# A change to a kernel

A Trainium2 kernel in raw Bass. Each change is traced through the code before it is run; then its result is given, and at the end why.

## The inputs

From the reference program:

~~~python
D_MODEL = 1024
BATCH = 1
SEQ = 256
DEPTH = 2
CHUNK = 64
HEAD_DIM = 64
SWA_HEADS = 8
SWA_KV_HEADS = 2
SWA_GROUP = SWA_HEADS // SWA_KV_HEADS
SWA_WINDOW = 128
SWA_WIN_CHUNKS = (SWA_WINDOW + CHUNK - 1) // CHUNK
RWKV_HEADS = 4
RWKV_W_RANK = 64
RWKV_A_RANK = 64
RWKV_G_RANK = 128
RWKV_GN_EPS = 64e-5
FOX_HEADS = 4
FOX_BLOCK = 128
DSA_HEADS = 4
IDX_HEADS = 4
IDX_DIM = 64
DSA_TOPK_MAX = 256
DSA_BLOCK = 128
D_FF = 2816
N_EXPERTS = 8
TOP_K = 2
D_FF_EXPERT = 1408
N_DENSE = (DEPTH + 1) // 2
N_MOE = DEPTH // 2
N_BRANCHES = 4
DN_ALPHA = (2 * DEPTH) ** 0.25
DN_BETA = (8 * DEPTH) ** -0.25
LN_EPS = 1e-5
ATTN_SCALE = HEAD_DIM ** -0.5
IDX_SCALE = IDX_DIM ** -0.5
IDX_W_SCALE = IDX_HEADS ** -0.5
SWA_Q = SWA_HEADS * HEAD_DIM
SWA_KV = SWA_KV_HEADS * HEAD_DIM
RWKV_W = RWKV_HEADS * HEAD_DIM
FOX_W = FOX_HEADS * HEAD_DIM
DSA_W = DSA_HEADS * HEAD_DIM
MIX_WIDTHS = (SWA_Q, RWKV_W, FOX_W, DSA_W)
MIX_WIDTH = SWA_Q + RWKV_W + FOX_W + DSA_W
D_IN = sum(IN_GROUPS)
def setup_inputs(seed=0):
    out = dict(first_inputs(seed))
    for name, value in second_inputs(seed + 1).items():
        if name != "x":
            out[name + "_2"] = value
    return out
def setup_inputs(seed=0):
    import zlib
    import numpy as np
    out = dict(_drawn_inputs(seed))
    spreads = {}
    factors = {'swa_sinks': 8.0,
     'rwkv_w_up': 7.309,
     'rwkv_a0': 6.648,
     'rwkv_k_k': 7.495,
     'rwkv_k_a': 3.299,
     'rwkv_gn_g': 4.112,
     'rwkv_gn_b': 6.802,
     'gate_bias': 3.128,
     'router_b': 3.87,
     'norm_mem_q_2': 8.0,
     'norm_mem_kv_2': 8.0,
     'ev_q_gain_2': 8.0,
     'ev_k_gain_2': 8.0,
     'ev_b_s_2': 4.086,
     'ev_ln_g_2': 5.612,
     'ev_ln_b_2': 8.0,
     'od_b_g_2': 8.0,
     'od_o_gain_2': 3.782,
     'xa_q_gain_2': 8.0,
     'xa_k_gain_2': 8.0}
    for name, (base, spread) in spreads.items():
        noise = np.random.default_rng([zlib.crc32(name.encode()), seed]).standard_normal(out[name].shape)
        drawn = base * np.exp(spread * noise) if base else spread * noise
        out[name] = jnp.asarray(drawn.astype(out[name].dtype))
    for name, factor in factors.items():
        out[name] = (out[name] * factor).astype(out[name].dtype)
    return out
~~~

## The kernel

This version passes the check below. Parts that the changes do not touch are left out, as marked.

~~~python
import numpy as np
import concourse.bass as bass
from concourse import mybir
from contextlib import ExitStack
P = 128
S = 256
NT = S // P
D = 1024
KT = D // P
HD = 64
DEPTH = 2
CH = 64
# ... lines 13 to 37 left out
for _l in range(DEPTH):
    for _name, _n in (("mu", 8), ("w0", 2), ("a0", 2), ("k_k", 2), ("k_a", 2), ("r_k", 2), ("gn_g", 2), ("gn_b", 2),
# ... lines 40 to 216 left out
def program(nc, a, out):
# ... lines 218 to 221 left out
    with ctx:
# ... lines 223 to 225 left out
        def sem(name):
            if name not in sems:
                sems[name] = ctx.enter_context(nc.semaphore(name))
            return sems[name]
# ... lines 230 to 251 left out
        OT = sb("OT", [P, 10, S])
# ... lines 253 to 291 left out
        def col(name, n=0):
            return COL[:, _AT[name] + n:_AT[name] + n + 1]
# ... lines 294 to 323 left out
        GG = wk(6784, 512).rearrange("p (f n) -> p f n", f=2)
        YT = wk(1024, 512).rearrange("p (f n) -> p f n", f=2)
# ... lines 326 to 331 left out
        E = [wk(3584 + 512 * n, 512) for n in range(4)] + [smx[:, 0:512], smx[:, 512:1024]] \
            + [wk(5632 + 512 * n, 512) for n in range(2)]
        REL = OT[:, 0:4, :]
        SCORE = OT[:, 8:10, :]
# ... lines 336 to 350 left out
        MEM = OT[:, 0:8, :].rearrange("p (t x) n -> p t (x n)", t=NT)
# ... lines 352 to 378 left out
        def part(flat, u):
# ... lines 380 to 385 left out
        def raw(u):
            n = RAW_AT[u]
            return part(RAW[:, n, :] if n < RING else XRAW[:, n - RING, :], u)
        def wlo(u):
            n = RAW_AT[u]
            return part(WL[:, n, :] if n < RING else XWL[:, n - RING, :], u)
        def whi(u):
            n = HIGH_AT[u]
            return part(WH[:, n, :] if n < HALF else XWH[:, n - HALF, :], u)
# ... lines 395 to 507 left out
            def expert(b, e):
                u0 = U0["moe"] + len(EXP_UNITS) * b
                w1, w3 = (a[n][0].rearrange("e (k p) n -> p (e k) n", p=P) for n in ("exp_w1", "exp_w3"))
                w2 = a["exp_w2"][0].rearrange("e (k p) n -> p (e k) n", p=P)
                n_up = ET if b < DENSE else N_EUP
                for i in range(n_up):
                    u = u0 + i
                    free(u)
                    n = PLACES[u][1] // 2
                    k0, nk = (4 * (i % 2), 4) if PLACES[u][0] == "half" else (0, KT)
                    c0 = P * i if b < DENSE else 2 * P * (i // 2)
                    for at, w in ((0, w1), (n, w3)):
                        put(u, raw(u)[:, :, at:at + n], w[:, bass.ds(e * KT + k0, nk), c0:c0 + n])
                for i, kn in enumerate(EXP_DOWN):
                    u = u0 + n_up + i
                    free(u)
                    for x in range(2):
                        if kn == 1:
                            put(u, raw(u)[:, :, x * 512:(x + 1) * 512], w2[:, bass.ds(e * ET + 2 * i, 1), x * 512:(x + 1) * 512])
                        else:
                            put(u, raw(u)[:, x:x + 1, :], w2[:, bass.ds(e * ET + 2 * i + x, 1), :])
            def simple(stage, parts, w_out, out_rows=(0, 2, 4, 6)):
                u = U0[stage]
                for w, blocks in parts:
                    for i in blocks:
                        free(u)
                        cols(u, w, 256 * i)
                        u += 1
                for r0 in out_rows:
                    free(u)
                    rows(u, tiled(w_out), r0)
                    u += 1
            mix(0)
            ffn("ffn0", a["ffn_w1"][0], 0, a["ffn_w3"][0], 0, a["ffn_w2"][0])
            mix(1)
            sp.wait_ge(sem("merge_taken"), 16 * DEPTH)
            sp.wait_ge(sem("routing"), 2)
            for j in range(NEXP):
                expert(j, sp.value_load(IDS[0:1, j:j + 1], min_val=0, max_val=NEXP - 1))
            simple("ev", [(a["ev_w_in_2"][0], EV_COLS), (a["xa_w_kv_2"][0], range(N_KV))], a["ev_w_out_2"][0], EV_ROWS)
            for L in range(DEPTH):
                if L == 1:
                    simple("gla", [(a["od_w_in_2"][0], GLA_COLS), (a["xa_w_kv_2"][1], range(N_KV))], a["od_w_out_2"][0])
                simple(f"xa{L}", [(a["xa_w_q_2"][L], range(4)), (a["xa_w_kv_2"][L], (6, 7))], a["xa_w_out_2"][L])
                ffn(f"ffn{L + 1}", a["ffn_w_gu_2"][L], 0, a["ffn_w_gu_2"][L], DFF, a["ffn_w_down_2"][L])
            for t in range(NT):
                sp.wait_ge(sem("x_final"), t + 1)
                sp.dma_start(out.rearrange("(t p) n -> p t n", p=P)[:, t, :], X[:, t, :]).then_inc(sem("x_out"), 16)
            sp.wait_ge(sem("x_out"), 32)
        @block.gpsimd
        def _(pool):
            def lora(L):
                if L:
                    pool.wait_ge(sem("lora_out"), 3 * L)
                pool.dma_start(LORA[0:64, 0:256], a["rwkv_w_up"][L]).then_inc(sem("lora_loaded"), 16)
                pool.dma_start(LORA[64:128, 0:256], a["rwkv_a_up"][L]).then_inc(sem("lora_loaded"), 16)
                pool.dma_start(LORA[:, 256:512], a["rwkv_g_up"][L]).then_inc(sem("lora_loaded"), 16)
            def rows(name, L, k):
                pool.dma_start(ROWS[:, 0:D], a["ln_g"][L, k:k + 1, :].rearrange("a n -> (a n)").partition_broadcast(P))\
                    .then_inc(sem("rows_loaded"), 16)
                pool.dma_start(ROWS[:, D:2 * D],
                               a["ln_b"][L, k:k + 1, :].rearrange("a n -> (a n)").partition_broadcast(P))\
                    .then_inc(sem("rows_loaded"), 16)
            for L in range(DEPTH):
                lora(L)
                if L == 0:
                    pool.dma_start(RW[:, :, :], a["router_w"][0].rearrange("(k p) n -> p k n", p=P))\
                        .then_inc(sem("small_in"), 16)
                    pool.dma_start(G1[:, :, :], a["od_w_g1_2"][0].rearrange("(k p) n -> p k n", p=P))\
# ... lines 577 to 583 stand in the diff
                    pool.wait_ge(sem("merge_taken"), 16 * L + k + 5)
                    if k > 1:
                        pool.wait_ge(sem("merge_added"), 10 * L + min(k - 1, 8))
                    acc = MRG[:, 2 * fp:2 * fp + 2, :]
                    nc.gpsimd.tensor_tensor(acc, MTMP[:, k % 4, :, :], acc, ALU.add)\
                        .then_inc(sem("merge_added"), 1)
                if L == 0:
                    pool.wait_ge(sem("normed"), 2)
                    rows("ffn", L, 1)
            pool.dma_start(MEM[:, :, :], a["mem_2"].rearrange("(t p) n -> p t n", p=P)).then_inc(sem("mem_loaded"), 16)
            for t in range(NT):
                pool.dma_start(POSI[:, t:t + 1], a["positions_2"].rearrange("b (t p) -> t p b", p=P)[t])\
                    .then_inc(sem("pos_loaded"), 16)
            at = _AT["inv_freq"]
            pool.dma_start(INV, a["cols"][0:8, at:at + 1].rearrange("p a -> (p a)").partition_broadcast(P), allow_slow_non_contiguous=True)\
                .then_inc(sem("pos_loaded"), 16)
            pool.wait_ge(sem("gemm_done"), used_value(U0["moe"] + DENSE * len(DENSE_UNITS) - 1))
            rows("ffn", 1, 1)
            pool.wait_ge(sem("normed"), pass_value("ln_moe", 1))
            for dst, src in ((ROWS[:, 0:1024], a["ev_b_s_2"][0]), (ROWS[:, 1024:1536], a["ev_ln_g_2"][0]),
                             (ROWS[:, 1536:2048], a["ev_ln_b_2"][0])):
                pool.dma_start(dst, src.rearrange("g n -> (g n)").partition_broadcast(P))\
                    .then_inc(sem("gm_loaded"), 16)
            pool.dma_start(wk(2048, 1024).rearrange("p (g j) -> p g j", g=8),
                           a["ev_w_s_2"][0].rearrange("g i j -> i g j")).then_inc(sem("gm_loaded"), 16)
            pool.dma_start(LORA[0:16, :], a["od_w_g2_2"][0]).then_inc(sem("gm_loaded"), 16)
        @block.tensor
        def _(pe):
            mm = nc.tensor.matmul
            fences = [0]
            XT, OTS, HID = (XTH, XTL), (OTH, OTL), (HIDH, HIDL)
            OT8S, OTWS = (OTH, OT8L), (OTWH, OTWL)
            def fence(ins):
                fences[0] += 1
                ins.then_inc(sem("row_tile_fence"), 1)
                pe.wait_ge(sem("row_tile_fence"), fences[0])
            def high_in(u, more=0):
                pe.wait_ge(sem("wh_ready"), split_value(u) + more)
            def low_in(u, more=0):
                pe.wait_ge(sem("wl_ready"), split_value(u) + more)
            def transposed(name, src, t):
                if name in PASS_NO:
                    pe.wait_ge(sem("normed"), pass_value(name, t))
                for k in range(KT):
                    last = nc.tensor.transpose(bank[2 + 2 * t + k // 4][:, (k % 4) * P:(k % 4 + 1) * P],
                                               src[:, t, k * P:(k + 1) * P], ident)
                    if k % 4 == 3:
                        last.then_inc(sem("xt_psum"), 1)
            def high_part(name, t, k):
                if k % 4 == 0:
                    pe.wait_ge(sem("xth_ready"), 4 * NORM_NO[name] + 2 * t + k // 4 + 1)
            def low_part(name, t, k):
                if k % 4 == 0:
                    pe.wait_ge(sem("xt_ready"), 4 * NORM_NO[name] + 2 * t + k // 4 + 1)
            def bank_free(stage, i):
                if ACT0[stage] + i - 1 > 0:
                    pe.wait_ge(sem("proj_taken"), ACT0[stage] + i - 1)
            def columns(dst, u, ks, c, src, k0=0, more=0):
                wh, wl = whi(u), wlo(u)
                n = len(ks)
                for i, x in enumerate(src):
                    for j, k in enumerate(ks):
                        mm(dst, wh[:, k, c:c + P], x[:, k0 + j, :], start=(i == 0 and j == 0), stop=False)
                low_in(u, more)
                for j, k in enumerate(ks):
                    last = mm(dst, wl[:, k, c:c + P], src[0][:, k0 + j, :], start=False, stop=(j == n - 1))
                return last
            def feat(stage, u, i):
                high_in(u)
# ... lines 653 to 845 left out
                    pe.wait_ge(sem("ctx_taken"), n)
# ... lines 847 to 850 left out
                last.then_inc(sem("ctx_psum"), 1)
# ... lines 852 to 877 left out
                pe.wait_ge(sem("ctx_taken"), n)
# ... lines 879 to 882 left out
                last.then_inc(sem("ctx_psum"), 1)
            def mix(L):
# ... lines 885 to 910 left out
                mm(bank[5][:, :], bones, E[5], start=True, stop=True).then_inc(sem("kk_sum"), 1)
# ... lines 912 to 915 left out
                mm(bank[5][:, :], bones, E[5], start=True, stop=True).then_inc(sem("rkr_sum"), 1)
# ... lines 917 to 1080 left out
                mm(bank[6][:, :], bones, YT.rearrange("p f n -> p (f n)"), start=True, stop=True)\
                    .then_inc(sem("gn_sum"), 1)
                def beside(i):
                    if i == 1:
                        pe.wait_ge(sem("gn_square"), L + 1)
                        mm(bank[7][:, :], bones, E[0], start=True, stop=True).then_inc(sem("gn_var"), 1)
# ... lines 1087 to 1092 left out
                pe.wait_ge(sem("ctx_taken"), UNITS[stage][0] + len(UNITS[stage][1]))
# ... lines 1094 to 1393 left out
                def step(i):
                    if i < 8:
                        if i % 2 == 0:
                            pe.wait_ge(sem("q_ready"), 4 * L + i // 2 + 1)
                        scores(n0 + i, units[i])
                    if i < 4:
                        for _ in range(XA_FILL[i]):
                            next(pieces)
                    if i == 1:
                        queries_turned(3)
                    if 2 <= i < 10:
                        turn(n0 + i - 2, units[i - 2])
                    if i >= 3:
                        if i == 7:
                            pe.wait_ge(sem("proj_taken"), ACT0[stage] + 2)
                        context(n0 + i - 3, units[i - 3])
# ... lines 1410 to 1496 left out
        def _(act):
            av = nc.scalar.activation
            chain = [0]
            def step(ins):
                chain[0] += 1
                ins.then_inc(sem("act_step"), 1)
                act.wait_ge(sem("act_step"), chain[0])
            def xt_out(name, t, gain=None):
                tt = slice(t * P, (t + 1) * P)
                for b in range(2):
# ... lines 1507 to 1510 left out
                    else:
                        for i in range(4):
                            last = av(XTH[:, 4 * b + i, tt], src[:, i, :], ACT.Copy, scale=col(gain, 4 * b + i))
# ... lines 1514 to 1522 left out
            def ot_high(pieces, n_ctx=None, dst=OTH):
                if n_ctx is not None:
                    act.wait_ge(sem("ctx_taken"), n_ctx)
                for lo, hi in pieces:
                    av(dst[:, lo:hi, :], OT[:, lo:hi, :], ACT.Copy).then_inc(sem("ot_high"), 1)
# ... lines 1528 to 1530 left out
            def memory_high(L):
                for k in range(KT):
                    last = av(MT[L][0][:, k, :], MTN[:, k, :], ACT.Copy, scale=col(f"norm_kv{L}", k))
# ... lines 1534 to 1550 left out
            def key_roots(L):
                av(TINY[:, 40:48], TINY[:, 32:40], ACT.Sqrt, scale=1.0 / 256, bias=col("eps_rms")).then_inc(sem("k_root"), 1)
            def keys_out(L):
                act.wait_ge(sem("kt_psum"), L + 1)
                for h in range(4):
                    for e in range(2):
                        last = av(F[:, 16 + 2 * h + e, :], half(K_BANKS[h])[:, e, :], ACT.Copy, scale=col(f"xk_gain{L}", e))
# ... lines 1558 to 1581 left out
                    act.wait_ge(sem("ctx_psum"), n)
                av(PT[:, :, 0:w], half(PT_BANK)[:, :, 0:w], ACT.Copy).then_inc(sem("pt_ready"), 1)
            def pair_ctx_out(n, unit):
                _, _, _, o0 = pair_at(*unit)
                t = unit[2]
                act.wait_ge(sem("ctx_psum"), n + 1)
                av(OT[:, o0, t * P:(t + 1) * P], bank[CTX_BANK][:, 0:P], ACT.Copy).then_inc(sem("ctx_taken"), 1)
# ... lines 1589 to 1595 left out
                act.wait_ge(sem("ctx_psum"), n - 1)
                av(PT[:, n % 2, :], half(0)[:, 0, :], ACT.Copy).then_inc(sem("pt_ready"), 1)
            def ctx_out(n, unit):
                _, h, t = unit
                act.wait_ge(sem("ctx_psum"), n + 1)
                av(OT[:, 2 * h:2 * h + 2, t * P:(t + 1) * P], bank[1][:, 0:S].rearrange("p (e n) -> p e n", e=2), ACT.Copy)\
                    .then_inc(sem("ctx_taken"), 1)
# ... lines 1603 to 1615 left out
            def mix(L):
# ... lines 1617 to 1626 left out
                for i, (c0, dest) in enumerate(FEATS):
# ... lines 1628 to 1642 left out
                    if i == 5:
                        if L == 0:
                            act.wait_ge(sem("params_in"), 48)
                        act.wait_ge(sem("lora_out"), 3 * L + 1)
                        for m in range(2):
                            last = av(E[0][:, m * S:(m + 1) * S], half(2)[:, m, :], ACT.Sigmoid, bias=col(f"w0{L}", m))
                        last.then_inc(sem("lora_taken"), 1)
                        act.wait_ge(sem("lora_out"), 3 * L + 2)
                        for m in range(2):
                            last = av(E[2][:, m * S:(m + 1) * S], half(3)[:, m, :], ACT.Sigmoid, bias=col(f"a0{L}", m))
                        last.then_inc(sem("lora_taken"), 1)
                        act.wait_ge(sem("lora_out"), 3 * L + 3)
                        av(GG, half(4), ACT.Copy).then_inc(sem("lora_taken"), 1)
                    if i == 6:
                        act.wait_ge(sem("kk_sum"), L + 1)
                        av(E[5], bank[5][:, :], ACT.Sqrt, bias=col("eps_kk")).then_inc(sem("kk_root"), 1)
                    if i == 7:
                        act.wait_ge(sem("scan_ready"), L + 1)
                        av(E[3], E[1], ACT.Exp)
                        av(E[4], E[1], ACT.Exp, scale=-1.0)
                        av(E[6], E[6], ACT.Exp).then_inc(sem("exps_ready"), 1)
                ahead(u0 + N_FEATS)
                for w in range(3):
                    act.wait_ge(sem("tok_psum"), 3 * L + w + 1)
                    av(TOK[:, w, :, :], half(2 + w), ACT.Copy).then_inc(sem("tok_ready"), 1)
                ahead(u0 + N_FEATS + 1)
                proj(stage, N_FEATS, [(TM[:, t, :], bank[6 + t][:, 0:TM_COLS], ACT.Copy, None) for t in range(NT)], 1)
                ahead(u0 + N_PROJ)
                def gates(slot):
                    for j in GATES_DONE[slot]:
                        i = N_TAKEN + j
                        fn = ACT.Sigmoid if j < RAW_GATE else ACT.Identity
                        proj(stage, i, [(G[:, 2 * j + e, :], half(i % 2)[:, e, :], fn, col(f"gate{L}", 2 * j + e))
                                        for e in range(2)], 1)
                        if j < N_GATES - 1:
                            ahead(u0 + N_PROJ + j + 1)
                act.wait_ge(sem("foxz_ready"), L + 1)
                z = TINY[:, 40:48]
                step(av(TINY[:, 48:56], z, ACT.Abs))
                step(av(TINY[:, 48:56], TINY[:, 48:56], ACT.Exp, scale=-1.0))
                av(TINY[:, 48:56], TINY[:, 48:56], ACT.Ln, bias=1.0).then_inc(sem("foxl_ready"), 1)
                if L == 0:
                    act.wait_ge(sem("small_in"), 32)
                    av(RWH[:, :, :], RW[:, :, :], ACT.Copy).then_inc(sem("small_high"), 1)
                    av(G1H[:, :, :], G1[:, :, :], ACT.Copy).then_inc(sem("small_high"), 1)
                for slot in ("gram0", "gram1", "t0"):
                    gates(slot)
                for lv in range(1, 6):
                    for g in range(2):
                        act.wait_ge(sem("t1_psum"), 12 * L + 2 * lv + g + 1)
                        if lv > 1:
                            act.wait_ge(sem("xu_psum"), 10 * L + 2 * lv - 3 + g)
                        av(T1[:, 4 * g:4 * g + 4, :], bank[2 + g][:, 0:4 * CH].rearrange("p (i n) -> p i n", i=4), ACT.Copy)\
                            .then_inc(sem("t1_ready"), 1)
                    gates(f"t{lv}")
                    gates(f"x{lv}")
                for c in range(NCH):
                    gates(f"r{c}")
                    act.wait_ge(sem("y_psum"), NCH * L + c + 1)
                    av(YT[:, :, c * CH:(c + 1) * CH], bank[4][:, 0:2 * CH].rearrange("p (f n) -> p f n", f=2), ACT.Copy)\
                        .then_inc(sem("y_taken"), 1)
                    if c < 3:
                        gates(f"s{c}")
                    if c in (1, 3):
                        act.wait_ge(sem("idx_scores"), 2 * L + c // 2 + 1)
                        if c == 3:
                            act.wait_ge(sem("idx_acc"), 2 * L + 1)
                        av(REL[:, 0:2, :], half(6), ACT.Relu, scale=HD ** -0.5)
                        av(REL[:, 2:4, :], half(7), ACT.Relu, scale=HD ** -0.5).then_inc(sem("idx_relu"), 1)
                gates(f"s{NCH - 1}")
                n0 = UNITS[stage][0]
                def beside(i):
                    if i == 1:
                        act.wait_ge(sem("gn_var"), L + 1)
                        av(E[1], bank[7][:, :], ACT.Sqrt, scale=1.0 / HD, bias=col("eps_gn")).then_inc(sem("gn_root"), 1)
                    if i == 11:
                        ot_high([(0, 4)], n0 + 8)
                def behind(i):
                    if i < 17:
# ... lines 1722 to 1727 stand in the diff
                    lo = max(8 * br, 2 * RAW_GATE)
                    raw_g = G[:, lo:8 * br + 8, :]
                    av(raw_g, raw_g, ACT.Sigmoid).then_inc(sem("gates_open"), 1)
                opened(1)
                ahead(u + 1)
                opened(2)
                ahead(u + 2)
                opened(3)
                for n in range(3, 6):
                    ahead(u + n)
                def mrg_high(fp):
                    if fp < 2:
                        act.wait_ge(sem("merged"), 2 * L + fp + 1)
                    else:
                        act.wait_ge(sem("merge_added"), 10 * L + 7 + fp)
                    av(XTH[:, 2 * fp:2 * fp + 2, :], MRG[:, 2 * fp:2 * fp + 2, :], ACT.Copy).then_inc(sem("mrg_high"), 1)
                mrg_high(0)
                mrg_high(1)
                ahead(u + 6)
                mrg_high(2)
                mrg_high(3)
                for n in range(7, 9):
                    ahead(u + n)
            def root(name, t):
                centred = name in ("ffn0", "mix1", "moe", "ln_moe")
                if name == "ev":
                    act.wait_ge(sem("normed"), pass_value("ln_moe", t))
                else:
                    act.wait_ge(sem("summed"), NT * SUM_NO[name] + t + 1)
                if centred:
                    sq = av(SQ, X[:, t, :], ACT.Square, bias=TINY[:, 124 + t:125 + t], accum_out=TINY[:, 64 + t:65 + t])
                else:
                    sq = av(SQ if name == "ev" else XN[:, t, :], X[:, t, :], ACT.Square, accum_out=TINY[:, 64 + t:65 + t])
                step(sq)
                av(TINY[:, 66 + t:67 + t], TINY[:, 64 + t:65 + t], ACT.Sqrt, scale=1.0 / D,
                   bias=col("eps_ln" if centred else "eps_rms")).then_inc(sem("root_ready"), 1)
            def opening(names, u, gain=None):
                av(TINY[:, 78:79], col("eps_rms"), ACT.Sqrt)
                for name in names:
                    root(name, 0)
                split_high(u)
                xt_out(names[-1], 0, gain)
                split_high(u + 1)
                for name in names:
                    root(name, 1)
                xt_out(names[-1], 1, gain)
            def tokens_high(t):
                act.wait_ge(sem("normed"), pass_value("moe", t))
                av(XKH[:, t, :], X[:, t, :], ACT.Copy).then_inc(sem("tokens_high"), 1)
            def lows(bk, job, more=0):
                act.wait_ge(sem("gemm_done"), job + 1 + more)
                for e in range(2):
                    last = av(UPS[:, bk, e, :], half(UP_BANKS[bk][e])[:, 1, :], ACT.Copy)
                last.then_inc(sem("lows_out"), 1)
            def silu(bk, n, more=0):
                act.wait_ge(sem("sum_ready"), n + 1 + more)
                av(SIL[:, bk, :], UPS[:, bk, 0, :], ACT.Silu).then_inc(sem("silu_ready"), 1)
            def ffn(stage):
                u0, h0, job = U0[stage], H0[stage], JOB0[stage]
                with act.Fori(0, FT // RING) as r:
                    for i in range(RING):
                        lows(i % 2, job + i, RING * r)
                        ahead(u0 + i + 1, 2 * 16 * r, RING * r)
                        silu(i % 2, h0 + i, RING * r)
                for i in range(FT // RING * RING, FT):
                    lows(i % 2, job + i)
                    ahead(u0 + i + 1)
                    silu(i % 2, h0 + i)
                for i in range(1, FT // 2 - 1):
                    ahead(u0 + FT + i)
            def moe():
# ... lines 1799 to 1827 left out
                av(TINY[:, 78:79], col("eps_rms"), ACT.Sqrt)
# ... lines 1829 to 1836 left out
                av(TINY[:, 74:76], TINY[:, 72:74], ACT.Sqrt, scale=1.0 / D, bias=col("eps_rms"))\
# ... lines 1838 to 1865 left out
                for b in range(NBLK):
                    for n in range(len(EXP_UNITS)):
# ... lines 1868 to 1885 left out
                        if n == 13 and b == 2:
# ... lines 1887 to 1889 left out
                            av(COS, COS, ACT.Sin, scale=-1.0, bias=col("half_pi")).then_inc(sem("rope_table"), 1)
# ... lines 1891 to 1894 left out
                av(TINY[:, 78:79], col("eps_rms"), ACT.Sqrt)
# ... lines 1896 to 1904 left out
            def ev():
# ... lines 1906 to 1912 left out
                av(TINY[:, 160:192], TINY[:, 128:160], ACT.Sqrt, scale=1.0 / HD, bias=col("eps_rms"))\
# ... lines 1914 to 1927 left out
                av(TINY[:, 96:112], TINY[:, 80:96], ACT.Sqrt, scale=1.0 / HD, bias=col("eps_rms"))\
# ... lines 1929 to 1949 left out
            def xa(L):
# ... lines 1951 to 1954 left out
                def query_roots(i):
# ... lines 1956 to 1961 left out
                    av(TINY[:, at + 8:at + 10], TINY[:, at:at + 2], ACT.Sqrt, scale=1.0 / S, bias=col("eps_rms"))\
                        .then_inc(sem("q_root"), 1)
                def queries_out(i):
                    act.wait_ge(sem("qt_psum"), 4 * L + i + 1)
                    for e in range(2):
                        last = av(F[:, 2 * i + e, :], half(2 + i % 2)[:, e, :], ACT.Copy, scale=col(f"xq_gain{L}", e))
# ... lines 1968 to 1997 left out
            def gla():
# ... lines 1999 to 2008 left out
                for h in range(4):
                    last = av(GB[:, h * S:(h + 1) * S], half(2 + h // 2)[:, h % 2, :], ACT.Identity, bias=col("b_g", h))
# ... lines 2011 to 2038 left out
                def out_roots(t):
# ... lines 2040 to 2044 left out
                    av(TINY[:, 136 + 4 * t:140 + 4 * t], TINY[:, 128 + 4 * t:132 + 4 * t], ACT.Sqrt, scale=1.0 / S,
                       bias=col("eps_rms")).then_inc(sem("go_root"), 1)
                def out_high(t):
                    act.wait_ge(sem("gla_done"), t + 1)
                    for lo, hi in PAIRS:
                        av(OTH[:, lo:hi, t * P:(t + 1) * P], OT[:, lo:hi, t * P:(t + 1) * P], ACT.Copy)\
# ... lines 2051 to 2086 left out
        def _(dve):
# ... lines 2088 to 2090 left out
            def step(ins):
                chain[0] += 1
                ins.then_inc(sem("dve_step"), 1)
                dve.wait_ge(sem("dve_step"), chain[0])
            def signal(ins, name):
                made[name] = made.get(name, 0) + 1
                ins.then_inc(sem(name), 1)
                dve.wait_ge(sem(name), made[name])
# ... lines 2099 to 2105 left out
            def xt_low(name, t, gain=None):
                tt = slice(t * P, (t + 1) * P)
                for b in range(2):
# ... lines 2109 to 2113 left out
                    else:
                        for i in range(4):
                            last = stt(XTL[:, 4 * b + i, tt], src[:, i, :], col(gain, 4 * b + i),
                                       XTH[:, 4 * b + i, tt].bitcast(fp32), ALU.mult, ALU.subtract)
                    last.then_inc(sem("xt_ready"), 1)
            def ot_low(stage, n, pieces, high=OTH, dst=OTL):
                for lo, hi in pieces:
                    n += 1
                    dve.wait_ge(sem("ot_high"), OT0[stage] + n)
                    v.tensor_tensor(dst[:, lo:hi, :], OT[:, lo:hi, :], high[:, lo:hi, :].bitcast(fp32), ALU.subtract)\
                        .then_inc(sem("ot_low"), 1)
            PAIRS = [(2 * i, 2 * i + 2) for i in range(4)]
            def memory_low(L):
                for j in range(4):
                    dve.wait_ge(sem("mth_ready"), 4 * L + j + 1)
                    for k in (2 * j, 2 * j + 1):
                        last = stt(MT[L][1][:, k, :], MTN[:, k, :], col(f"norm_kv{L}", k), MT[L][0][:, k, :].bitcast(fp32),
                                   ALU.mult, ALU.subtract)
                    last.then_inc(sem("mt_ready"), 1)
            def keys_scaled(L):
                dve.wait_ge(sem("k_root"), L + 1)
                step(v.reciprocal(TINY[:, 48:56], TINY[:, 40:48]))
# ... lines 2136 to 2157 left out
            def pair_normalised(n, unit):
# ... lines 2159 to 2164 left out
                step(v.reciprocal(ri, rs))
# ... lines 2166 to 2182 left out
            def normalised(n, unit):
# ... lines 2184 to 2186 left out
                step(v.reciprocal(ri, rs))
                signal(v.tensor_scalar(SMX[:, n % 4, :], SMX[:, n % 4, :], ri, None, ALU.mult), "probs_ready")
            def mix(L):
# ... lines 2190 to 2208 left out
                for m in range(8):
                    last = stt(F[:, F_R + m, :], DT[:, m, :], col(f"mu{L}", m), F[:, F_R + m, :], ALU.mult, ALU.add)
                signal(last, "shift_done")
                for m in range(2):
                    last = v.tensor_scalar(cols(E[7], m * S, S), F[:, F_K + m, :], col(f"k_k{L}", m), None, ALU.mult)
                step(last)
                signal(v.tensor_tensor(E[5], E[7], E[7], ALU.mult), "kk_square")
                low(u0 + 6)
                dve.wait_ge(sem("lora_taken"), 3 * L + 1)
                step(v.tensor_scalar(E[0], E[0], -float(np.exp(-0.5)), None, ALU.mult))
                step(v.tensor_tensor_scan(E[1], keep, E[0], 0.0, ALU.mult, ALU.add))
                signal(v.tensor_tensor(E[6], E[1], E[0], ALU.subtract), "scan_ready")
                low(u0 + 7)
                dve.wait_ge(sem("lora_taken"), 3 * L + 2)
                for m in range(2):
                    last = v.tensor_scalar(cols(E[0], m * S, S), cols(E[2], m * S, S), -1.0, col(f"k_a{L}", m),
                                           ALU.add, ALU.mult)
                step(last)
                for m in range(2):
                    last = stt(F[:, F_K + m, :], cols(E[0], m * S, S), 1.0, F[:, F_K + m, :], ALU.add, ALU.mult)
                step(last)
                dve.wait_ge(sem("kk_root"), L + 1)
                step(v.reciprocal(E[5], E[5]))
                step(v.tensor_tensor(E[7], E[7], E[5], ALU.mult))
                low(u0 + 8)
                for m in range(2):
                    last = stt(cols(E[5], m * S, S), F[:, F_R + m, :], col(f"r_k{L}", m), F[:, F_K + m, :],
# ... lines 2236 to 2241 left out
                for f in range(2):
                    stt(AR[:, f, :, 0, :], tiles(cols(E[7], f * S, S)), -1.0, tiles(cols(E[6], f * S, S)), ALU.mult, ALU.mult)
                    v.tensor_tensor(AR[:, f, :, 1, :], tiles(F[:, F_R + f, :]), tiles(cols(E[3], f * S, S)), ALU.mult)
                v.tensor_copy(TINY[:, 112:120].rearrange("p (x o) -> p x o", o=1),
                              E[3].rearrange("p (x n) -> p x n", n=CH)[:, :, CH - 1:CH])
                two = lambda x: x.rearrange("p (f n) -> p f n", f=2)
                v.tensor_tensor(BKT[:, 1, :, :], F[:, F_K:F_K + 2, :], two(E[4]), ALU.mult)
                step(v.tensor_tensor(E[1], E[7], E[2], ALU.mult))
                signal(v.tensor_tensor(BKT[:, 0, :, :], two(E[1]), two(E[4]), ALU.mult), "rwkv_factors")
                low(u0 + 10)
                dve.wait_ge(sem("rkr_sum"), L + 1)
                signal(v.tensor_tensor(OT[:, 6:8, :], half(5), F[:, F_V:F_V + 2, :], ALU.mult), "bonus_taken")
# ... lines 2254 to 2301 left out
                for lv in range(1, 6):
                    if lv < 5:
                        for g in range(2):
                            dve.wait_ge(sem("t1_psum"), 12 * L + 2 * lv + g + 1)
                            ins = level(lv + 1, g)
                        step(ins)
                    for g in range(2):
                        i = slice(4 * g, 4 * g + 4)
                        dve.wait_ge(sem("xu_psum"), 10 * L + 2 * lv - 1 + g)
                        if lv < 5:
                            v.tensor_tensor(XI[:, i, :], quad(4 + g), XI[:, i, :], ALU.add)
                        ins = v.tensor_tensor(XIT[:, i, :], quad(6 + g), XIT[:, i, :], ALU.add)
                        if lv < 5:
                            signal(ins, "lm_ready")
                    if lv == 5:
                        signal(ins, "inverse_ready")
                        signal(v.memset(STB[0], 0.0), "state_ready")
                    gates_low(f"t{lv}")
                    gates_low(f"x{lv}")
                def index_scores(t):
                    dve.wait_ge(sem("idx_relu"), 2 * L + t + 1)
                    step(v.tensor_scalar(SCORE[:, t, :], REL[:, 0, :], iw[:, t, 0:1], None, ALU.mult))
                    for h in range(1, 4):
                        ins = stt(SCORE[:, t, :], REL[:, 2 * (h % 2) + h // 2, :], iw[:, t, h:h + 1], SCORE[:, t, :],
                                  ALU.mult, ALU.add)
                        if h < 3:
                            step(ins)
                    signal(ins, "idx_acc")
                for c in range(NCH):
                    n = NCH * L + c
                    tc = slice(CH * (c % 2), CH * (c % 2) + CH)
                    dve.wait_ge(sem("r1_psum"), n + 1)
                    signal(v.tensor_copy(R1[tc, :], bank[2][tc, 0:256]), "r1_ready")
                    for f in range(2):
                        ins = v.tensor_scalar(STW[:, f, :], STB[c % 2][:, f, :], TINY[:, 112 + 4 * f + c:113 + 4 * f + c],
                                              None, ALU.mult)
                    step(ins)
                    dve.wait_ge(sem("sa_psum"), n + 1)
                    signal(v.tensor_copy(SA[tc, :], bank[3][tc, 0:256]), "sa_ready")
                    dve.wait_ge(sem("st_psum"), n + 1)
                    for f in range(2):
                        ins = stt(STB[(c + 1) % 2][:, f, :], bank[5][:, f * HD:(f + 1) * HD],
                                  TINY[:, 112 + 4 * f + c:113 + 4 * f + c], STW[:, f, :], ALU.mult, ALU.add)
                    signal(ins, "state_ready")
                    gates_low(f"r{c}")
                    gates_low(f"s{c}")
                    if c == 0:
                        dve.wait_ge(sem("foxc_psum"), L + 1)
                        signal(v.tensor_scalar(C8[0:4, :], bank[7][0:4, 0:S], 1.0 / SCORE_SCALE["fox"], None, ALU.mult),
                               "c8_ready")
                    if c == 2:
                        index_scores(0)
                def select(r):
                    t = r // (TOPK // 8)
                    best = TINY[:, 72:80]
                    step(v.max(out=best, in_=SCORE[:, t, :]))
                    step(v.match_replace(out=SCORE[:, t, :], in_to_replace=best, in_values=SCORE[:, t, :],
                                         imm_value=TAKEN))
                yt = YT.rearrange("p f n -> p (f n)")
                def beside(i):
                    gates_low(f"a{i}")
                    if i == 16:
                        for j in GATES_DONE["a16"]:
                            low(gates + j + 2)
                    if i == 0:
                        dve.wait_ge(sem("gn_sum"), L + 1)
                        dve.wait_ge(sem("y_taken"), NCH * (L + 1))
                        step(stt(yt, bank[6][:, :], -1.0 / HD, yt, ALU.mult, ALU.add))
# ... lines 2370 to 2385 stand in the diff
                    if i == 11:
                        step(v.tensor_scalar(SEL[:, :, :], SCORE, -2e30, NEG, ALU.is_ge, ALU.mult))
                        ot_low(stage, 0, [(0, 4)])
                attention(stage, beside)
                ot_low(stage, 1, [(4, 10)])
                u = gates + N_GATES
                j = 0
                def mrg_low(fp):
                    pair = slice(2 * fp, 2 * fp + 2)
                    dve.wait_ge(sem("mrg_high"), 4 * L + fp + 1)
                    v.tensor_tensor(XTL[:, pair, :], MRG[:, pair, :], XTH[:, pair, :].bitcast(fp32), ALU.subtract)\
                        .then_inc(sem("mrg_low"), 1)
                for _, _, parts in BRANCHES:
                    for c in range(2):
                        if u == gates + N_GATES + 5:
                            mrg_low(0)
                            mrg_low(1)
                        if u > gates + N_GATES:
                            low(u + 1)
                        for br, _, _, _ in parts:
                            if c == 0 and 4 * br + 3 >= RAW_GATE:
                                dve.wait_ge(sem("gates_open"), OPENED * (L + 1) - 3 + br)
                            for fp in (2 * c, 2 * c + 1):
                                dve.wait_ge(sem("gemm_done"), used_value(gates + N_GATES - 1) + j + 1)
                                g = G[:, 8 * br + 2 * fp:8 * br + 2 * fp + 2, :]
                                acc = MRG[:, 2 * fp:2 * fp + 2, :]
                                if br == 0:
                                    signal(v.tensor_tensor(acc, g, half(MERGE_BANKS[j % 4]), ALU.mult), "merge_taken")
                                else:
                                    if j >= 8:
                                        dve.wait_ge(sem("merge_added"), 10 * L + j - 7)
                                    signal(v.tensor_tensor(MTMP[:, j % 4, :, :], g, half(MERGE_BANKS[j % 4]), ALU.mult), "merge_taken")
                                    if br == 3 and fp < 2:
                                        dve.wait_ge(sem("merge_added"), 10 * L + fp + 3)
                                        v.tensor_tensor(acc, MTMP[:, j % 4, :, :], acc, ALU.add).then_inc(sem("merged"), 1)
                                j += 1
                        u += 1
                low(u + 1)
                mrg_low(2)
                mrg_low(3)
                for i in range(1, 3):
                    low(u + i + 1)
            def product_done(stage, t):
                if t == 0:
                    dve.wait_ge(sem("front_done"), FRONT0[stage] + 1)
                elif stage == "moe":
                    dve.wait_ge(sem("moe_out"), 1)
                else:
                    dve.wait_ge(sem("gemm_done"), used_value(STAGE_END[stage] - 1))
            def layer_norm(k, stage, name, u):
                sums = TINY[:, 120:124].rearrange("p (t h) -> p t h", t=NT)
                def added(t):
                    product_done(stage, t)
                    for h in range(2):
                        hc = slice(h * 512, (h + 1) * 512)
                        y = bank[2 + 2 * t + h][:, :]
                        ins = stt(X[:, t, hc], X[:, t, hc], ALPHA, y, ALU.mult, ALU.add, accum_out=sums[:, t, h:h + 1])
                    step(ins)
                    signal(v.tensor_scalar(TINY[:, 124 + t:125 + t], sums[:, t, 0:1], sums[:, t, 1:2], -1.0 / D,
                                           ALU.add, ALU.mult), "summed")
                def centred(t):
                    step(stt(XN[:, t, :], X[:, t, :], TINY[:, 124 + t:125 + t], ROWS[:, 0:D], ALU.add, ALU.mult))
                def scaled_up(t):
                    dve.wait_ge(sem("root_ready"), pass_value(name, t))
                    step(v.reciprocal(TINY[:, 68 + t:69 + t], TINY[:, 66 + t:67 + t]))
                    signal(stt(X[:, t, :], XN[:, t, :], TINY[:, 68 + t:69 + t], ROWS[:, D:2 * D], ALU.mult, ALU.add), "normed")
                added(0)
                dve.wait_ge(sem("rows_loaded"), 32 * (k + 1))
# ... lines 2454 to 2463 left out
            def moe_norm(t):
# ... lines 2465 to 2477 left out
                step(v.reciprocal(TINY[:, 68 + t:69 + t], TINY[:, 66 + t:67 + t]))
# ... lines 2479 to 2481 left out
                step(v.reciprocal(TINY[:, 68 + t:69 + t], TINY[:, 66 + t:67 + t]))
# ... lines 2483 to 2493 left out
            def normed(name, t):
                dve.wait_ge(sem("root_ready"), pass_value(name, t))
                step(v.reciprocal(TINY[:, 68 + t:69 + t], TINY[:, 66 + t:67 + t]))
# ... lines 2497 to 2560 left out
            def combination(comb):
# ... lines 2562 to 2564 left out
                step(v.reciprocal(TINY[:, 154:156], TINY[:, 152:154]))
# ... lines 2566 to 2586 left out
            def moe():
# ... lines 2588 to 2636 left out
                def dense(p):
# ... lines 2638 to 2645 left out
                    for i in range(N_CHUNKS):
# ... lines 2647 to 2653 left out
                        if p == DENSE - 1 and i == 0:
                            for w, name in enumerate(("q_gain", "k_gain")):
                                ins = v.tensor_scalar(SEL[:, 0, HD * w:HD * (w + 1)], ident[:, 0:HD], col(name), None, ALU.mult)
# ... lines 2657 to 2692 left out
                step(v.reciprocal(TINY[:, 76:78], TINY[:, 74:76]))
# ... lines 2694 to 2719 left out
            def ev():
# ... lines 2721 to 2736 left out
                step(v.reciprocal(TINY[:, 192:224], TINY[:, 160:192]))
# ... lines 2738 to 2780 left out
                step(v.reciprocal(TINY[:, 80:96], TINY[:, 96:112]))
# ... lines 2782 to 2793 left out
                for g in range(8):
                    hb = HD * (g % 2)
                    ins = v.tensor_tensor(OT[hb:hb + HD, 4 + g // 2, :].rearrange("p (t n) -> p t n", t=NT),
# ... lines 2797 to 2800 left out
                signal(v.tensor_tensor(OT[:, 4:8, :], OT[:, 4:8, :], F[:, 8:12, :], ALU.mult), "ev_made")
# ... lines 2802 to 2817 left out
            def xa(L, former):
# ... lines 2819 to 2822 left out
                for i in range(4):
                    dve.wait_ge(sem("q_root"), 4 * L + i + 1)
                    at = 224 + 2 * i
                    step(v.reciprocal(TINY[:, at:at + 2], TINY[:, at - 8:at - 6]))
# ... lines 2827 to 2844 left out
            def gla():
# ... lines 2846 to 2885 left out
                for m in range(8):
                    if m % 2 == 0:
                        dve.wait_ge(sem("proj_taken"), ACT0["gla"] + 9 + m // 2)
                    v.tensor_scalar(F[:, 8 + m, :], F[:, 8 + m, :], col("o_gain", m), None, ALU.mult)
# ... lines 2890 to 2896 left out
                def out_scaled(t):
                    dve.wait_ge(sem("go_root"), t + 1)
                    step(v.reciprocal(TINY[:, 144 + 4 * t:148 + 4 * t], TINY[:, 136 + 4 * t:140 + 4 * t]))
# ... lines 2900 to 2904 left out
                def out_gated(t):
                    dve.wait_ge(sem("oturn_psum"), t + 1)
                    tt = slice(t * P, (t + 1) * P)
                    for b in range(2):
                        ins = v.tensor_tensor(OT[:, 4 * b:4 * b + 4, tt],
# ... lines 2910 to 2912 left out
                def out_low(t):
                    for n, (lo, hi) in enumerate(PAIRS):
                        tt = slice(t * P, (t + 1) * P)
                        dve.wait_ge(sem("ot_high"), OT0["gla"] + 4 * t + n + 1)
                        v.tensor_tensor(OT8L[:, lo:hi, tt], OT[:, lo:hi, tt], OTH[:, lo:hi, tt].bitcast(fp32), ALU.subtract)\
# ... lines 2918 to 2948 left out
            for part in range(4):
# ... lines 2950 to 2953 left out
            for part in range(1, 4):
# ... lines 2955 to 2966 left out
def kernel(**inputs):
# ... lines 2968 to 2975 left out
    for L in range(DEPTH):
        for name, key in (("mu", "rwkv_mu"), ("w0", "rwkv_w0"), ("a0", "rwkv_a0"), ("k_k", "rwkv_k_k"), ("k_a", "rwkv_k_a"),
                          ("r_k", "rwkv_r_k"), ("gn_g", "rwkv_gn_g"), ("gn_b", "rwkv_gn_b"), ("gate", "gate_bias"),
# ... lines 2979 to 3010 left out
~~~

## The check

Each version is built for the chip and then run in the instruction-level simulator with its race detector on. The run must end, and the outputs must be finite and agree with the reference within bounds. A version can fail by a data race, a semaphore race, a deadlock, NaN or inf, wrong values, a read of memory that it has not written, or a refusal by the build. The simulator fills memory that was never written with NaN and refuses most reads of bytes that still belong to an earlier tile. The race detector takes semaphore waits and drains, with what follows from them, as order. Queue order serves between TensorE's matmuls and transposes, except in the row-tile case below; on another engine it does not order a compute instruction's write after an earlier compute instruction's read, whatever the distance. It also counts as data races, when nothing orders them, two engines on one PSUM bank and 32-partition quadrant, reads included; two matmuls from different row tiles of one tiling mode into one bank and quadrant; and two Pool instructions in which different Q7 cores both read or both write the same 16 partitions, the cores being counted from each operand's start partition. A wait on an engine's compute instruction covers its earlier compute instructions. Most reads of SBUF or PSUM bytes last written under another tensor's name are refused, padding included.

## Change 1, to the kernel above

~~~diff
--- before.py
+++ after.py
@@ -577,7 +577,18 @@
                         .then_inc(sem("small_in"), 16)
                 pool.wait_ge(sem("shift_done"), L + 1)
                 nc.gpsimd.memset(G[:, 16:24, :], 0.0).then_inc(sem("grams_cleared"), 1)
-                pool.wait_ge(sem("rwkv_done"), L + 1)
+                for f in range(2):
+                    pool.wait_ge(sem("rwkv_done"), 8 * L + 2)
+                    nc.gpsimd.tensor_tensor(YT[:, f, :], YT[:, f, :], E[1][:, S * f:S * (f + 1)], ALU.mult).then_inc(sem("rwkv_done"), 1)
+                for f in range(2):
+                    pool.wait_ge(sem("rwkv_done"), 8 * L + 4)
+                    nc.gpsimd.tensor_scalar(YT[:, f, :], YT[:, f, :], col(f"gn_g{L}", f), col(f"gn_b{L}", f), ALU.mult, ALU.add)\
+                        .then_inc(sem("rwkv_done"), 1)
+                pool.wait_ge(sem("rwkv_done"), 8 * L + 6)
+                nc.gpsimd.tensor_tensor(YT, YT, OT[:, 6:8, :], ALU.add).then_inc(sem("rwkv_done"), 1)
+                pool.wait_ge(sem("rwkv_done"), 8 * L + 7)
+                nc.gpsimd.tensor_tensor(OT[:, 4:6, :], YT, GG, ALU.mult).then_inc(sem("rwkv_done"), 1)
+                pool.wait_ge(sem("rwkv_done"), 8 * L + 8)
                 rows("mix", L, 0)
                 for k in (0, 1, 2, 3, 4, 5, 6, 7, 10, 11):
                     fp = (k % 2 + 2 * (k // 4)) if k < 8 else k - 8
@@ -1722,6 +1733,7 @@
                         gates(f"a{i}")
                 attention(stage, beside, behind)
                 u = u0 + N_PROJ + N_GATES
+                act.wait_ge(sem("rwkv_done"), 8 * L + 8)
                 ot_high([(4, 10)], n0 + len(UNITS[stage][1]))
                 ahead(u)
                 def opened(br):
@@ -2370,16 +2382,10 @@
                         signal(v.tensor_tensor(E[0], yt, yt, ALU.mult), "gn_square")
                         index_scores(1)
                         step(v.tensor_tensor(SCORE, SCORE, admit, ALU.add))
-                    if i == 2:
+                    if i in (3, 4):
                         dve.wait_ge(sem("gn_root"), L + 1)
-                        step(v.reciprocal(E[1], E[1]))
-                        step(v.tensor_tensor(yt, yt, E[1], ALU.mult))
-                        for f in range(2):
-                            last = v.tensor_scalar(YT[:, f, :], YT[:, f, :], col(f"gn_g{L}", f), col(f"gn_b{L}", f),
-                                                   ALU.mult, ALU.add)
-                        step(last)
-                        step(v.tensor_tensor(YT, YT, OT[:, 6:8, :], ALU.add))
-                        signal(v.tensor_tensor(OT[:, 4:6, :], YT, GG, ALU.mult), "rwkv_done")
+                        part = E[1][:, S * (i - 3):S * (i - 2)]
+                        v.reciprocal(part, part).then_inc(sem("rwkv_done"), 1)
                     if 3 <= i < 11:
                         select(2 * i - 6)
                         select(2 * i - 5)
~~~

### Trace

1. Hunks in order.
 - Pool block: `pool.wait_ge(sem("rwkv_done"), L + 1)` becomes six Pool instructions over YT, E[1], the gn_g and gn_b columns, OT[:, 6:8], GG and OT[:, 4:6], with waits 8L+2, 8L+4, 8L+6, 8L+7 and 8L+8.
 - Act `mix`: a wait for 8L+8 before `ot_high([(4, 10)], ...)`.
 - DVE `beside`: the group-norm tail at i == 2 is gone. At i == 3 and i == 4 each half of E[1] gets a reciprocal that increments `rwkv_done`.

2. The semaphore count. For L=0, DVE at i=3 makes 1 and at i=4 makes 2. Pool waits for 2, and its f=0 multiply makes 3. Its f=1 multiply waits for 2 again, already met, and makes 4. Pool waits for 4, and the two tensor_scalars make 5 and 6. It waits for 6, and the add makes 7. It waits for 7, and the final multiply makes 8. For L=1 the same run goes 9, 10, then 11 to 16, with waits 10, 12, 14, 15, 16. The totals agree with 8 per layer.

3. Can a wait be met by the wrong increments? No Pool increment can come before both DVE ones, because the first Pool op waits for 8L+2. DVE's L=1 increments follow `gn_root` at 2, which Act makes after its own wait for 8. Pool's wait for 8 at L=0 precedes its `merge_added` increments, and DVE waits on those in the layer-0 merge. So the two layers' increments do not mix.

4. Does it deadlock? Act waits for 8L+8 after `attention(stage, beside, behind)`. In layer 0 Pool needs only `shift_done` and DVE's two reciprocals. Those need `gn_root`, which Act makes at its i == 1. DVE's `ot_low(stage, 1, [(4, 10)])` waits for Act's `ot_high`, after the reciprocals. No cycle appears in the printed lines.

5. Are the operands legal on Pool? YT and GG are `wk(...)` slices, and E[1] is `wk(4096, 512)`. OT is made by `sb("OT", ...)` and the columns come from COL. `wk` is left out, but DMAs fill `wk(2048, 1024)` and DMA cannot reach PSUM, so it is SBUF. GpSimd's ban on PSUM is therefore not hit. Shapes: YT[:, f, :] is [128, 256] and E[1][:, 256f:256(f+1)] is [128, 256]. YT, OT[:, 6:8, :], GG and OT[:, 4:6, :] are all [128, 2, 256].

6. E[1] and YT. Act writes E[1] and signals `gn_root`; DVE waits for it, then takes columns 0:256 at i=3 and 256:512 at i=4. The halves are disjoint, so no `step` is needed between them. Pool reads E[1] after the count 8L+2, which covers both. DVE's centring write of YT at i == 0 is an earlier DVE instruction, so the same wait covers it. PE's read of YT for `gn_sum` is waited for by DVE at i == 0. GG is written by Act before it makes `gn_root`, which DVE has waited for.

7. Pool after Pool. The Trainium skill says consecutive Pool instructions are no barrier between Q7 cores; here every dependent pair has a semaphore wait between, and all operands start at partition 0. The f=0 and f=1 ops touch different columns. This chain holds.

8. Now OT[:, 6:8, :], which Pool reads in its fifth op. DVE writes the bonus there: `signal(v.tensor_tensor(OT[:, 6:8, :], half(5), ...), "bonus_taken")`. That write precedes the reciprocals, so the read sees it. The question is who writes those blocks next. In the reference `MIX_WIDTHS = (SWA_Q, RWKV_W, FOX_W, DSA_W)` is 512, 256, 256, 256, or blocks 0:4, 4:6, 6:8, 8:10 of OT. The RWKV result goes to 4:6 and `ot_high([(0, 4)], n0 + 8)` takes the first eight units as blocks 0:4, which fits that map. Blocks 6:8 are then the FOX context, and `ot_high([(4, 10)], ...)` takes them after all units. Act writes the contexts within `attention`: `av(OT[:, o0, t * P:(t + 1) * P], bank[CTX_BANK][:, 0:P], ACT.Copy).then_inc(sem("ctx_taken"), 1)`.

9. Is that Act write held behind Pool's read? Before it stands `act.wait_ge(sem("ctx_psum"), n + 1)`, a PE increment. PE's inputs for it come from `pt_ready` on Act and from the DVE probabilities. Before the change, DVE itself read OT[:, 6:8] at i == 2, ahead of the later units' probabilities on DVE, so `probs_ready` through PE to `ctx_psum` carried the order. Now DVE issues only reciprocals at i=3 and i=4, and waits for nothing from Pool. Pool's increments 3 to 8 are waited for by Pool itself and by Act's new wait, which stands after `attention` has returned. The FOX context copies lie inside it.

10. A middle trip with numbers, L=0. SWA has eight units (four pairs by two token tiles), n = 0 to 7. Unit 8 is the first FOX one, and its context copy writes one of OT blocks 6 and 7. Pool must finish four ops over 256 columns each after DVE's i=4 before its fifth even begins. In time it may well finish first, since units 5 to 8 lie between, but elapsed time is not an order to the detector. Pool's read of OT[:, 6:8] and Act's write of OT[:, 6, ...] have no semaphore path between them in the printed lines. `attention` and the exact `pair_at` values are left out. A left-out wait for the old `rwkv_done` value would be met by DVE's increments, before Pool's fifth op.

11. The write of OT[:, 4:6]. Act reads it in `ot_high([(4, 10)])` behind 8L+8, and DVE's `ot_low` follows `ot_high`. That access is closed. YT next changes hands at `rows("mix", L, 0)`, behind Pool's own wait for 8L+8; GG does so after Act's wait: DVE's merge into MRG stands after `ot_low`, itself behind Act, so even an alias would be ordered.

12. SCORE is OT[:, 8:10] and REL is OT[:, 0:4]; Pool touches neither. The new name `part` in `beside` is assigned before its use. `rows("mix", L, 0)` still stands behind the complete chain, and the merge waits after it keep their counts.

13. Weighing. Counts, operands and the Pool chain hold. The one fault is the moved read of OT[:, 6:8] on Pool against Act's FOX context copies, a write after a read across engines that nothing orders. It needs no particular timing for a detector that works by order. The values would probably still be right, so the forecast is a data race, met in layer 0.

Verdict before the run: it fails with a data race (chance of passing: 8 in 100).

### Result

The version failed with a data race.

~~~text
RaceCondition: Single-core race (core 0)
WRITE(OT_59) without proper synchronization with prior op READ(OT_59) which is Pool instruction #16, but this WRITE is only synchronized with Pool instructions through #10.
Prior Instruction I-2301 :  PL TensorTensor wait:S[rwkv_done]>=6 out=[dt.float32@WK_63_set+1024:[[7552, 128], [1, 512]]] in=[dt.float32@WK_63_set+1024:[[7552, 128], [1, 512]], dt.float32@OT_59_set+1536:[[2560, 128], [1, 512]]] op=AluOpType.add  update:S[rwkv_done]++1
Current Instruction I-16951 : ACT Activation wait:S[ctx_psum]>=9 out=[dt.float32@OT_59_set+1536:[[2560, 128], [1, 128]]] in=[dt.float32@bank_set+3584:[[4096, 128], [1, 128]], 0, 1, 0] func=ActivationFunctionType.Copy  update:S[ctx_taken]++1
~~~

## Trying a fix

Steps 8 to 10 found this fault. Pool instruction #16, the add behind `rwkv_done` >= 6, reads OT offset 1536, block 6 (6 x 256); Act's unit 8 copy, behind `ctx_psum` >= 9, overwrites it, ordered only through #10. A DVE wait before unit 8's probabilities restores the path.

~~~diff
--- before.py
+++ after.py
@@ -2387,4 +2387,6 @@
                         part = E[1][:, S * (i - 3):S * (i - 2)]
                         v.reciprocal(part, part).then_inc(sem("rwkv_done"), 1)
+                    if i == 6:
+                        dve.wait_ge(sem("rwkv_done"), 8 * L + 8)
                     if 3 <= i < 11:
                         select(2 * i - 6)
~~~

Likely DVE makes unit 8's probabilities after `beside(6)`, so the new wait reaches Act through PE and `ctx_psum`. Waiting for 8L + 8 covers the GG read too. Pool's chain needs only DVE's reciprocals at 3 and 4, so no cycle arises, and no count changes. What remains is the left-out order inside `attention`, or a reuse of YT, E[1] or GG before step 6 that the first race hid. Chance of passing: 85 in 100.

The patched version passed the check.

The pass, in the simulator and not on a chip, shows that the wait in DVE's `beside(6)` reaches Act before unit 8's copy, which the try guessed from left-out lines. It cures the race. Waiting for 8L+8 is one count more than the add needs, 8L+7, and it lets DVE go past step 6 only when Pool's chain has ended. A wait in Act's `beside`, ahead of unit 8's copy, may be another place.

## Why change 1 failed

A write on one engine after a read of the same bytes on another needs an ordered path from the read to the write. The check takes semaphore waits and drains, with what follows from them, as order; elapsed time is not among them. Before the change DVE read the bonus itself at i == 2; its later work for the units, through PE and `ctx_psum`, likely gave the order, though `attention` is left out.

A chip is exposed too: the Trainium skill's architecture overview says engines run in parallel and unsynchronised access to the same memory is a real hazard. A late Pool add would take the context as bonus. Whether the timing bites is not run.

The trace in hindsight. The forecast was right. Steps 8 to 10 decided it. Step 9's old path through `probs_ready` and step 10's "units 5 to 8 lie between" rested on left-out lines, as did the "four pairs by two token tiles" of step 10. The patched version's pass settles, for the simulator, the doubts of steps 2 to 4: the `rwkv_done` counts and the absence of deadlock. It shows no race over YT and GG either, the subject of step 11, but with the new DVE wait in place, so it does not test the reuse without that wait.

To carry over. When a read moves to another engine, find the next writer of each buffer it reads and check that this write is ordered after the new read, by the writer's own wait or through another engine that it waits for. A wait placed only before the consumer of the result can come too late for an overwritten input.
